# A change to a kernel

A Trainium2 kernel in raw Bass. Each change is traced through the code before it is run; then its result is given, and at the end why.

## The inputs

From the reference program:

~~~python
D_MODEL = 1024
BATCH = 1
SEQ = 256
DEPTH = 2
CHUNK = 64
N_A = DEPTH // 2
N_B = DEPTH - N_A
HGRN_EXPAND = 128
HGRN_HEADS = D_MODEL // 128
HGRN_FDIM = HGRN_HEADS * HGRN_EXPAND
HGRN_VDIM = D_MODEL // HGRN_HEADS
DIFF_HEADS = D_MODEL // 128
DIFF_HEAD_DIM = D_MODEL // DIFF_HEADS // 2
Q_BLOCK = 128
REL_BUCKETS = 32
REL_MAX_DIST = 128
D_FF = 4 * D_MODEL
EPS = 1e-6
NEG_INF = -1e30
DEPTH_2 = 1
PLE_DIM = 256
MIX_WIDTH = D_MODEL
ATTN_WIDTH = MIX_WIDTH // 2
CONV_WIDTH = MIX_WIDTH - ATTN_WIDTH
V_DIM = 64
NOPE_DIM = 64
ROPE_DIM = 32
N_ATTN_HEADS = ATTN_WIDTH // V_DIM
Q_RANK = D_MODEL // 4
KV_RANK = D_MODEL // 4
N_CONV_GROUPS = 8
CONV_K = 3
IN_COLS = Q_RANK + KV_RANK + ROPE_DIM + 3 * CONV_WIDTH
D_FF_2 = ((8 * D_MODEL // 3 + 255) // 256) * 256
ROPE_THETA = 10000.0
_drawn_inputs = setup_inputs
def setup_inputs(seed=0):
    out = dict(first_inputs(seed))
    for name, value in second_inputs(seed + 1).items():
        if name != "x":
            out[name + "_2"] = value
    return out
def setup_inputs(seed=0):
    import zlib
    import numpy as np
    out = dict(_drawn_inputs(seed))
    spreads = {}
    factors = {'b_norm_pre': 3.206,
     'q_norm_2': 8.0,
     'kv_norm_2': 3.491,
     'attn_group_norm_2': 3.529,
     'conv_group_norm_2': 3.605,
     'ffn_post_norm_2': 3.006,
     'ple_norm_2': 4.9}
    for name, (base, spread) in spreads.items():
        noise = np.random.default_rng([zlib.crc32(name.encode()), seed]).standard_normal(out[name].shape)
        drawn = base * np.exp(spread * noise) if base else spread * noise
        out[name] = __import__('jax').numpy.asarray(drawn.astype(out[name].dtype))
    for name, factor in factors.items():
        out[name] = (out[name] * factor).astype(out[name].dtype)
    return out
~~~

## The kernel

This version passes the check below. Parts that the changes do not touch are left out, as marked.

~~~python
import math
from contextlib import ExitStack
import numpy as np
import concourse.bass as bass
from concourse import mybir
F32 = mybir.dt.float32
F32R = mybir.dt.float32r
I32 = mybir.dt.int32
U32 = mybir.dt.uint32
ALU = mybir.AluOpType
ACT = mybir.ActivationFunctionType
AX = mybir.AxisListType
P = 128
D = 1024
S = 256
KT = D // P
# ... lines 17 to 20 left out
AH = 8
NOPE, ROPE, VD = 64, 32, 64
QD = NOPE + ROPE
RANK = D // 4
CONV = 512
# ... lines 26 to 38 left out
T_FREQ = T_SCAN + 2 * S
T_SIGN = T_FREQ + 1
T_BUCKET = T_SIGN + 1
REL = 512
TABLE_COLS = T_BUCKET + REL
# ... lines 44 to 75 left out
V_ATT, V_CNV, V_Q, V_KV2, V_GATE, V_SUBLN = 104, 108, 112, 114, 116, 117
N_VEC = 118
V_CONVW = N_VEC
# ... lines 79 to 87 left out
UNIT0, PAIR0, COPY0 = {}, {}, {}
_u = _p = _c = 0
for _name, _per, _pairs in STREAM:
    UNIT0[_name], PAIR0[_name], COPY0[_name] = _u, _p, _c
    _u += _per * _pairs if _per else 1
    _p += _pairs
    _c += _pairs - TOKEN_MAJOR.get(_name, 0)
N_UNITS = _u
# ... lines 96 to 103 stand in the diff
    NORM[_name], SQ0[_name] = _n, _s
    _s += _pairs
SQ_PAIRS = dict(NORM_LIST)
XS_LIST = [("x", 4), ("hgrn", 4), ("m0", 4), ("kv", 4), ("b", 4), ("attn", 4), ("m1", 4), ("mix", 4),
           ("cq", 1), ("ckv", 1), ("p", 1), ("att", 2), ("conv", 2), ("f", 4), ("last", 4)]
XS0, XN0 = {}, {}
# ... lines 110 to 116 left out
def layered_kernel(nc, a, out):
    ctx = ExitStack()
    with ctx:
# ... lines 120 to 123 left out
        def sb(name, shape, dt=F32):
            size = 4 * int(np.prod(shape[1:]))
            t = sb_at(name, shape, dt, top[0])
            top[0] += (size + 63) // 64 * 64
            return t
# ... lines 129 to 132 left out
        xs = sb("xs", [P, KT, 2 * S], F32R)
# ... lines 134 to 140 left out
        rstd2 = sb("rstd2", [P, S])
        fold = sb("fold", [P, S])
        rcol = sb("rcol", [P, 2])
        row_pick = sb("row_pick", [P, HEADS, P])
        table = sb("table", [P, TABLE_COLS])
        vec = sb("vec", [P, N_VEC + N_VEC2 + KT])
        vrow_pre = sb("vrow_pre", [KT, P])
# ... lines 148 to 155 stand in the diff
        cos = sb("cos", [P, S])
        sin = sb("sin", [P, S])
        smax = sb("smax", [P, 4, 2])
        ssum = sb("ssum", [P, 4, 2])
        srec = sb("srec", [P, 4, 2])
        scol = sb("scol", [P, 4, 2])
        arena = top[0]
        end = [arena]
        def over(name, shape, dt, at):
            size = 4 * int(np.prod(shape[1:]))
            assert arena + at + size <= nc.sbuf_usable_end, (name, arena + at + size, nc.sbuf_usable_end)
            end[0] = max(end[0], arena + at + size)
            return sb_at(name, shape, dt, arena + at)
        K8 = KT * S * 4
        hq = over("hq", [P, HEADS, S], F32, 0)
        hk = over("hk", [P, HEADS, S], F32, K8)
        hb = over("hb", [P, HEADS, S], F32, 2 * K8)
        hg = over("hg", [P, HEADS, S], F32, 3 * K8)
        hv = over("hv", [P, 2, D], F32, 4 * K8)
        lvl_d = over("lvl_d", [P, 2, HEADS * S], F32, 5 * K8)
# ... lines 176 to 181 stand in the diff
        aq = [over("aq0", [P, HEADS, S], F32, 2 * K8), over("aq1", [P, HEADS, S], F32, 3 * K8)]
        xs_b = over("xs_b", [P, KT, 2 * S], F32R, 4 * K8)
        hankel = over("hankel", [P, 2 * HEADS, S], F32, 6 * K8)
        prob = over("prob", [P, 4, 2, S], F32, 8 * K8)
        attn = over("attn", [P, 4, S], F32, 9 * K8)
        attn_t = over("attn_t", [P, 2, 2, S], F32, 9 * K8 + 4096)
        zc = over("zc", [P, 4, S], F32, 0)
        zr = over("zr", [P, S], F32, K8 // 2)
        cb = over("cb", [P, 4, S], F32, K8)
        cc = over("cc", [P, 4, S], F32, K8 + K8 // 2)
        cx = over("cx", [P, 4, S], F32, 2 * K8)
        cy = over("cy", [P, 4, S], F32, 2 * K8 + K8 // 2)
        lq = over("lq", [P, AH, S], F32, 3 * K8)
        lk = over("lk", [P, AH, S], F32, 4 * K8)
        lv = over("lv", [P, 2, AH * VD], F32, 5 * K8)
        lo_attn = over("lo_attn", [P, 4, S], F32, 5 * K8 + K8 // 2)
        xs_s = over("xs_s", [P, 6, 2 * S], F32R, 6 * K8)
        prow = over("prow", [P, 2, 2 * P], F32, 7 * K8 + K8 // 2)
        pcol = over("pcol", [P, 2, S], F32, 8 * K8 - 2048)
# ... lines 201 to 207 stand in the diff
        rel_dram = nc.dram_tensor("rel_rows", [16, REL], F32, kind="Internal").ap()
        def sem(name):
            return ctx.enter_context(nc.semaphore(name))
        raw_in = [sem(f"raw_in{i}") for i in range(SLOTS)]
        hi_ready = sem("hi_ready")
        lo_ready = sem("lo_ready")
        w_used = sem("w_used")
        small_ready = sem("small_ready")
        pair_copied = sem("pair_copied")
        pair_summed = sem("pair_summed")
        sq_ready = sem("sq_ready")
        sq_used = sem("sq_used")
        ms_ready = sem("ms_ready")
# ... lines 221 to 225 left out
        xn_ready = sem("xn_ready")
        xs_hi = sem("xs_hi")
# ... lines 228 to 266 left out
        attn_ready, attn_turned, attn_copied = sem("attn_ready"), sem("attn_turned"), sem("attn_copied")
        hankel_done = sem("hankel_done")
        kr_sum = sem("kr_sum")
        l_ready = sem("l_ready")
        lo_taken = sem("lo_taken")
        y_ready = sem("y_ready")
# ... lines 273 to 299 left out
        def _(sp):
# ... lines 301 to 305 left out
            def load(name, i, j, part, src, cols=QCOLS):
# ... lines 307 to 310 left out
                turn = g0 // SLOTS + reg * (stepu // 2)
                wait(sp, lo_ready, SLOTS * turn - SLOTS + s + 1)
# ... lines 313 to 315 left out
                sp.dma_start(dst, src).then_inc(raw_in[s], 16)
            def rows(w, row, nk, col, ncol):
                return w[bass.ds(row, nk * P), bass.ds(col, ncol)].rearrange("(k p) n -> p k n", p=P)
            def square(name, w, n_units, col0=0, peel=0):
                def body(i):
                    for j in range(2):
                        for part in range(2):
                            load(name, (2, i), j, part, rows(w, 4 * P * part, 4, 256 * (2 * i + j) + col0, 256))
                times(sp, n_units // 2, body, peel)
# ... lines 325 to 342 left out
            w_in2 = a["w_in_2"][0]
            for j in range(5):
                for part in range(2):
                    if j < 2:
                        src, cols = rows(w_in2, 4 * P * part, 4, 256 * j, 256), 1024
                    elif j == 2:
                        src, cols = rows(w_in2, 4 * P * part, 4, 2 * RANK, ROPE), 4 * ROPE
                    else:
                        src, cols = rows(w_in2, 4 * P * part, 4, 2 * RANK + ROPE + 256 * (j - 3), 256), 1024
                    load("in2", (2, 0), j, part, src, cols)
            for part in range(2):
                load("uq", (2, 0), 0, part, a["w_uq_2"][0][part * P:(part + 1) * P, :], AH * QD)
            for part in range(2):
                load("ukv", (2, 0), 0, part, a["w_ukv_2"][0][part * P:(part + 1) * P, :])
# ... lines 357 to 363 stand in the diff
            def gate_up(i):
                for j, w in enumerate((a["w_gate_2"][0], a["w_up_2"][0])):
                    for part in range(2):
                        load("gu", (2, i), j, part, rows(w, 4 * P * part, 4, 256 * i, 256))
            times(sp, 11, gate_up)
            def down2(i):
# ... lines 370 to 383 left out
        def _(pe):
            mm = nc.tensor.matmul
            def quantum(s, kt0, nk, last_kt, x, kind, pset, kk0=0):
                hi, lo = w_hi[:, s, :].rearrange("p (k n) -> p k n", k=4), w_lo[:, s, :].rearrange("p (k n) -> p k n", k=4)
                for kk in range(kk0, kk0 + nk):
                    kt = kt0 + kk
                    first, last = kt == 0, kt == last_kt
                    for n in range(2):
                        bank = 2 * pset + n
# ... lines 393 to 407 left out
            def first_two(name, x, waits, mid=None):
                u, p = UNIT0[name], PAIR0[name]
                pe.wait_ge(pair_summed, p)
                for b, k2 in ((0, 0), (1, 0), (0, 1), (1, 1), (0, 2), (0, 3), (1, 2), (1, 3)):
# ... lines 412 to 420 left out
                    if b == 0 and k2 % 2:
                        o.then_inc(w_used, 1)
                    elif (b, k2) == (1, 3):
                        o.then_inc(w_used, 2)
            def stream(name, x, kinds=("feat",), per=1, pairs=4, body_pairs=2, peel=0, last_kt=KT - 1, waits=None,
                       mid=None, two=False):
                peel = max(peel, int(two))
                u0, p0 = UNIT0[name], PAIR0[name]
                if mid is not None:
                    peel = max(peel, 1)
                def body(i):
# ... lines 432 to 434 left out
                    for b in range(body_pairs):
                        pr = i * body_pairs + b + p0
                        pset = (p0 + b) % 2
                        wait(pe, pair_summed, pr - 1)
# ... lines 439 to 465 left out
            def sums(name):
                wait(pe, ms_ready, NORM[name])
                for j in range(SQ_PAIRS[name]):
                    sum_pair(name, j)
# ... lines 470 to 532 left out
            def one_pair(name, j, kind, x, waits=None):
                u, p = UNIT0[name] + j, PAIR0[name] + j
                wait(pe, pair_summed, p - 1)
                for part in range(2):
                    pe.wait_ge(lo_ready, 2 * u + part + 1)
                    if waits is not None:
                        waits(4 * part, 4)
                    quantum((2 * u + part) % SLOTS, 4 * part, 4, KT - 1, x, kind, p % 2).then_inc(w_used, 1)
# ... lines 541 to 556 left out
            for j in range(4):
                wait(pe, o_copied, j - 1)
                for t in range(2):
                    hd, at = 2 * j + t, t * S
                    v0 = hv[:, 0, hd * P:(hd + 1) * P]
                    v1 = hv[:, 1, hd * P:(hd + 1) * P]
                    bank = B5 + j % 2
# ... lines 564 to 568 left out
            pe.wait_ge(pair_summed, PAIR0["g"] + 4)
            pe.wait_ge(picks_ready, 1)
            spread_heads("gate")
            pe.wait_ge(xn_ready, XN0["hgrn"] + 4)
            stream("a_out", xs, waits=xs_wait("hgrn"), two=True)
            sums("a_post")
            stream("up0", xs, pairs=16, waits=xs_wait("m0"), mid=lambda: sums("m0_pre"), two=True)
# ... lines 576 to 587 left out
            stream("k", xs, waits=xs_wait("kv"), mid=kv_sums, two=True)
# ... lines 589 to 593 left out
            def scores(c):
                hd, qt = c // 2, c % 2
                wait(pe, prob_ready, c - 3)
                keys = S if qt else P
# ... lines 598 to 602 left out
            def turn(c, banks):
                qt = c % 2
                pe.wait_ge(attn_ready, c + 1)
                wait(pe, attn_copied, c + 1 - len(banks))
                for kt in range(qt + 1):
                    o = nc.tensor.transpose(ps[:, banks[c % len(banks)], kt * P:(kt + 1) * P],
                                            attn[:, c % 4, kt * P:(kt + 1) * P], ident)
                o.then_inc(attn_turned, 1)
            def values(hd, c, v):
                pe.wait_ge(attn_copied, c + 1)
                if c < 16:
                    pe.wait_ge(o_copied, 4 + hd // 2)
                elif hd > 1:
                    pe.wait_ge(lo_taken, hd // 2)
# ... lines 617 to 631 left out
            pe.wait_ge(ms_ready, NORM["sub"])
# ... lines 633 to 641 left out
            pe.wait_ge(xn_ready, XN0["attn"] + 4)
            stream("b_out", xs, waits=xs_wait("attn"), two=True)
            sums("b_post")
            stream("up1", xs, pairs=16, waits=xs_wait("m1"), mid=lambda: sums("m1_pre"), two=True)
            stream("down1", us, per=4, waits=us_wait(16), last_kt=FF // P - 1)
            sums("m1_post")
# ... lines 648 to 656 stand in the diff
                    o = nc.tensor.transpose(ps[:, B7, t * S + m * P:t * S + (m + 1) * P],
                                            prow[:, m, t * P:(t + 1) * P], ident)
            o.then_inc(p_turned, 1)
            def short(name, x, xi, outs, xs_name):
                u, p0 = UNIT0[name], PAIR0[name]
                pe.wait_ge(xs_ready, XS0[xs_name] + 1)
                pe.wait_ge(lo_ready, 2 * u + 2)
                for j, (kind, cols) in enumerate(outs):
                    pe.wait_ge(pair_summed, p0 + j - 1)
                    for n in range(2):
                        bank = 2 * ((p0 + j) % 2) + n
                        for kt in range(2):
                            s, rows_ = (2 * u + kt) % SLOTS, P
                            xk = x[:, xi + kt, :]
                            if kind == "feat":
                                c0, c1 = cols[n]
                                rows_ = c1 - c0
                                mm(ps[0:rows_, bank, :], w_hi[:, s, c0:c1], xk, start=(kt == 0), stop=False)
                                if kt == 0:
                                    o = mm(ps[0:rows_, bank, 0:S], w_lo[:, s, c0:c1], xk[:, 0:S], start=False, stop=False)
                                else:
                                    o = mm(ps[0:rows_, bank, 0:S], w_lo[:, s, c0:c1], xk[:, 0:S], start=False, stop=True)
                            else:
                                c0, c1 = cols
                                xh, xl = xk[:, n * P:(n + 1) * P], xk[:, S + n * P:S + (n + 1) * P]
                                mm(ps[:, bank, 0:c1 - c0], xh, w_hi[:, s, c0:c1], start=(kt == 0), stop=False)
                                mm(ps[:, bank, 0:c1 - c0], xh, w_lo[:, s, c0:c1], start=False, stop=False)
                                o = mm(ps[:, bank, 0:c1 - c0], xl, w_hi[:, s, c0:c1], start=False, stop=(kt == 1))
                    if j < len(outs) - 1:
                        o.then_inc(small_ready, 1)
                    else:
                        o.then_inc(w_used, 2)
            tiles = [("feat", [(2 * j * P, (2 * j + 1) * P), ((2 * j + 1) * P, (2 * j + 2) * P)]) for j in range(4)]
            short("uq", xs_s, 0, tiles, "cq")
# ... lines 691 to 726 stand in the diff
            sums("mix_post")
            stream("gu", xs, pairs=22, waits=xs_wait("f"), mid=lambda: sums("f_pre"), two=True)
            stream("down2", us, per=3, waits=us_wait(32), last_kt=FF2 // P - 1)
            sums("f_post")
            stream("pg", xs, waits=xs_wait("last"), two=True)
            pe.wait_ge(pg_mul, 4)
# ... lines 733 to 740 left out
        def _(act):
            fn = nc.scalar.activation
            chain = [0]
            def link(ins):
                chain[0] += 1
                ins.then_inc(act_chain, 1)
                act.wait_ge(act_chain, chain[0])
            act.dma_start(table[:, 0:T_LEVEL], a["tables"][:, 0:T_LEVEL]).then_inc(tab_in, 16)
            def hi(unit, reg=0, stepu=0, part=0):
# ... lines 750 to 756 left out
                wait(act, w_used, g0 + 1 - SLOTS + reg * (2 * stepu))
# ... lines 758 to 781 left out
            def copy_second(pair_i, ready_sem, ready, pset, free, scale=1.0, rows_=P):
                wait(act, ready_sem, ready)
                wait(act, pair_summed, free)
                o = fn(tmp[0:rows_, pset, :, :], ps[0:rows_, 2 * pset:2 * pset + 2, S:2 * S], ACT.Copy, scale=scale)
                o.then_inc(pair_copied, 1)
            def steps(name, per=1, pairs=4, body_pairs=2, peel=0, post=None, copies=True, scale=1.0, root_of=None):
                u0, p0 = UNIT0[name], PAIR0[name]
# ... lines 789 to 804 left out
            def squares(name, src, ready_sem, ready, pairs=None, rows_src=None):
                s0 = SQ0[name]
                for j in range(SQ_PAIRS[name] if pairs is None else pairs):
                    square(name, j, src[:, 2 * j:2 * j + 2, :], ready_sem, ready + j + 1)
            def square(name, j, src, ready_sem, ready):
                s0 = SQ0[name]
                k = (s0 + j) % 4
                if ready_sem is not None:
                    act.wait_ge(ready_sem, ready)
                wait(act, sq_used, s0 + j - 3)
                fn(sq[:, 2 * k:2 * k + 2, :], src, ACT.Square).then_inc(sq_ready, 1)
            def root(name):
                act.wait_ge(ms_ready, NORM[name] + 1)
                link(fn(guess[:, :], ms[:, :], ACT.Ln))
                fn(guess[:, :], guess[:, :], ACT.Exp, scale=-0.5).then_inc(guess_ready, 1)
# ... lines 820 to 859 left out
            def one(name, j, copies=True, scale=1.0):
                u, p = UNIT0[name] + j, PAIR0[name] + j
                hi(u + 2, part=0)
                if copies:
                    copy_second(None, w_used, 2 * (u + 1), p % 2, p - 1, scale)
                hi(u + 2, part=1)
# ... lines 866 to 943 left out
            def deep_to_mo(name, per, post_name, folds=None):
                u0, p0 = UNIT0[name], PAIR0[name]
# ... lines 946 to 976 left out
            def softmax_exp(c, maps, scale):
                act.wait_ge(max_ready, c + 1)
                keys = S if c % 2 else P
                for m in range(maps):
                    bank = c % 4 if maps == 2 else B5 + c % 2
# ... lines 982 to 984 left out
            def turned(c, banks):
                act.wait_ge(attn_turned, c + 1)
                hd, qt = c // 2, c % 2
                if hd % 8 >= 2:
                    n = (hd % 8) // 2
                    act.wait_ge(o_ready if hd % 2 else head_done, (4 * (1 + (c >= 16)) if hd % 2 else 4 * (c >= 16)) + n)
                fn(attn_t[:, hd % 2, 0:qt + 1, qt * P:(qt + 1) * P],
                   ps[:, banks[c % len(banks)], 0:(qt + 1) * P].rearrange("p (k q) -> p k q", q=P), ACT.Copy)\
                    .then_inc(attn_copied, 1)
# ... lines 994 to 1010 left out
            def narrow_high(xname, src, dst):
                act.wait_ge(xn_ready, XN0[xname] + 1)
                fn(dst, src, ACT.Copy).then_inc(xs_hi, 1)
            one("in2", 0)
            root("mix_pre")
            one("in2", 1)
# ... lines 1017 to 1066 stand in the diff
                if j == 0:
                    root("ple")
                square("mix_post", j, mo[:, 2 * j:2 * j + 2, :], pair_summed, PAIR0["out2"] + j + 1)
            residual("mix_post", "f_pre", 4, V_F_PRE)
            u0, p0 = UNIT0["gu"], PAIR0["gu"]
            def gu_body(i):
                for b in range(2):
# ... lines 1074 to 1082 left out
                    else:
                        act.wait_ge(u_ready, i + 33)
                        fn(us[:, bass.ds(2 * i, 2), 0:S], mo[:, 4:6, :], ACT.Copy).then_inc(u_hi, 1)
# ... lines 1086 to 1089 left out
            for j in range(4):
                wait_h(act, 5, j)
                fn(xs[:, 2 * j:2 * j + 2, 0:S], h[:, 2 * j:2 * j + 2, :], ACT.Copy).then_inc(xs_hi, 1)
# ... lines 1093 to 1096 left out
            for m in range(2):
                act.wait_ge(row_turned, 2 * m + 1)
                fn(rowbuf[:, m, 0:512], ps[:, 4 + 2 * m, :], ACT.Copy).then_inc(row_copied[m], 1)
        @block.vector
        def _(dve):
            v = nc.vector
            chain = [0]
            def link(ins):
                chain[0] += 1
                ins.then_inc(dve_chain, 1)
                dve.wait_ge(dve_chain, chain[0])
            def lo(unit, reg=0, stepu=0, part=0):
# ... lines 1109 to 1115 left out
                raw, hi, dst = w_raw[:, s, :], w_hi[:, s, :].bitcast(F32), w_lo[:, s, :]
# ... lines 1117 to 1145 left out
            def total(pset, dst, rows_=P, scale=None):
                src = ps[0:rows_, 2 * pset:2 * pset + 2, 0:S]
# ... lines 1148 to 1150 left out
            def one(name, j, dst, take=None):
                u, p = UNIT0[name] + j, PAIR0[name] + j
                lo(u + 2, part=0)
                dve.wait_ge(pair_copied, COPY0[name] + j + 1)
                if take is None:
                    total(p % 2, dst).then_inc(pair_summed, 1)
                else:
                    take(p % 2)
                lo(u + 2, part=1)
            def one_r(name, j, dst, done=None, pre=None, rows_=P, scale=None, low_late=False):
                u, p = UNIT0[name] + j, PAIR0[name] + j
                lo(u + 2, part=0)
                if pre is not None:
                    lo(u + 2, part=1)
                    pre()
                dve.wait_ge(pair_copied, COPY0[name] + j + 1)
                total(p % 2, dst, scale=scale).then_inc(pair_summed, 1)
                dve.wait_ge(pair_summed, p + 1)
                o = v.tensor_tensor(dst, dst, rstd2x(), ALU.mult)
                if done is not None:
                    o.then_inc(done, 1)
                if pre is None and not low_late:
                    lo(u + 2, part=1)
# ... lines 1174 to 1187 left out
            def norm(name, width, dst=None, told=False):
                dst = rstd if dst is None else dst
                dve.wait_ge(sq_used, SQ0[name] + SQ_PAIRS[name])
                v.tensor_scalar(ms[:, :], ps[:, NS, 0:S], 1.0 / width, EPS, ALU.mult, ALU.add).then_inc(ms_ready, 1)
                dve.wait_ge(guess_ready, NORM[name] + 1)
                link(v.scalar_tensor_tensor(step[:, :], ms[:, :], -0.5, guess[:, :], ALU.mult, ALU.mult))
                link(v.tensor_tensor(step[:, :], step[:, :], guess[:, :], ALU.mult))
                o = v.scalar_tensor_tensor(dst[:, :], step[:, :], 1.5, guess[:, :], ALU.add, ALU.mult)
                if told:
                    o.then_inc(rstd_ready, 1)
                    told_count[0] += 1
                    dve.wait_ge(rstd_ready, told_count[0])
                else:
                    link(o)
# ... lines 1202 to 1205 left out
            def weigh(dst, src, wcol, tile, r=None):
                r = rstd if r is None else r
                return v.scalar_tensor_tensor(dst[:, tile, :], src[:, tile, :], vec[:, wcol + tile:wcol + tile + 1],
                                              r[:, :], ALU.mult, ALU.mult)
            def low(xname, j, src, dst, sj=None, dj=None):
                k = XS0[xname] + j
                sj = j if sj is None else sj
                dj = j if dj is None else dj
                dve.wait_ge(xs_hi, k + 1)
                v.tensor_tensor(dst[:, 2 * dj:2 * dj + 2, S:2 * S], src[:, 2 * sj:2 * sj + 2, :],
                                dst[:, 2 * dj:2 * dj + 2, 0:S].bitcast(F32), ALU.subtract).then_inc(xs_ready, 1)
# ... lines 1217 to 1222 left out
            def post(name, wcol, r, xname=None, wnext=None):
                norm(name, D)
                for j in range(4):
                    weigh(mo, mo, wcol, 2 * j)
                    o = weigh(mo, mo, wcol, 2 * j + 1)
                    if j == 0:
                        link(o)
                        v.tensor_tensor(h[:, 0:2, :], h[:, 0:2, :], mo[:, 0:2, :], ALU.add).then_inc(h_head, 1)
# ... lines 1231 to 1239 left out
            for g in range(4):
# ... lines 1241 to 1243 left out
                if g == 1:
                    dve.wait_ge(pre_turned, 1)
                    v.tensor_copy(vec[:, V_A_PRE:V_A_PRE + KT], ps[:, 3, 0:KT]).then_inc(pre_ready, 1)
# ... lines 1247 to 1259 left out
            def small_work():
                dve.wait_ge(vec_turned, 1)
                v.tensor_copy(vec[:, 0:V_A_PRE], ps[:, B5, 0:V_A_PRE]).then_inc(vec_ready, 1)
# ... lines 1263 to 1273 left out
            def small_work2():
# ... lines 1275 to 1278 left out
                v.tensor_scalar(small[:, 32:40], small[:, 16:24], -1.0, 1.0, ALU.mult, ALU.add).then_inc(lb_ready, 1)
# ... lines 1280 to 1285 left out
            def angles():
# ... lines 1287 to 1301 left out
                v.tensor_scalar(ang[:, 3, :], ang[:, 1, :], -1.0, math.pi / 2, ALU.mult, ALU.add).then_inc(ang_ready, 1)
            for j in range(4):
                one_r("q", j, hq[:, 2 * j:2 * j + 2, :], done=q_raw, pre=first_norm if j == 0 else None)
                if j == 1:
                    small_work()
                if j == 2:
# ... lines 1308 to 1314 stand in the diff
                pr = slice(2 * j, 2 * j + 2)
                dve.wait_ge(f_ln, j + 1)
                link(v.scalar_tensor_tensor(log_f[:, pr, :], hg[:, pr, :], 0.0, ta[:, pr, :], ALU.min, ALU.subtract))
                v.tensor_tensor(hk[:, pr, :], log_f[:, pr, :], hg[:, pr, :], ALU.subtract).then_inc(f_dif, 1)
                link(v.tensor_tensor(log_f[:, pr, :], log_f[:, pr, :], tb[:, pr, :], ALU.add))
                v.tensor_tensor_scan(hb[:, pr, :].rearrange("p a b -> p (a b)"), table[:, T_SCAN:T_SCAN + 2 * S],
# ... lines 1321 to 1363 left out
            def level_take(n):
                if n == N_LEVELS:
                    for quad in range(2):
                        c = 4 * n + quad
                        dve.wait_ge(lvl_scored, c + 1)
                        v.tensor_copy(acc0[:, 4 * quad:4 * quad + 4, P:S],
                                      ps[:, NS + c % 4, :].rearrange("p (h t) -> p h t", h=4)).then_inc(lvl_taken, 1)
# ... lines 1371 to 1398 left out
            def head_norms(name, xname, wcol, told):
                norm(name, P, dst=rstd2, told=True)
                for j in range(4):
                    pr = slice(2 * j, 2 * j + 2)
# ... lines 1403 to 1426 left out
            def up(name, first, pre_name):
                u0, p0, c0 = UNIT0[name], PAIR0[name], COPY0[name]
# ... lines 1429 to 1464 left out
            for j in range(4):
                def take(pset, j=j):
# ... lines 1467 to 1470 left out
                    o.then_inc(pair_summed, 1)
                    dve.wait_ge(pair_summed, PAIR0["bq"] + j + 1)
# ... lines 1473 to 1479 left out
            def row_max(c, maps):
                dve.wait_ge(scores_ready, c + 1)
                keys = S if c % 2 else P
                k = c % 4
                if maps == 2:
                    src = ps[:, c % 4, :].rearrange("p (m t) -> p m t", m=2)
                    link(v.tensor_reduce(scol[:, k, :], src[:, :, 0:keys], AX.X, ALU.max))
                    v.tensor_scalar(smax[:, k, :], scol[:, k, :], -1.0, None, ALU.mult).then_inc(max_ready, 1)
                else:
                    link(v.tensor_reduce(scol[:, k, 0:1], ps[:, B5 + c % 2, 0:keys], AX.X, ALU.max))
                    v.tensor_scalar(smax[:, k, 0:1], scol[:, k, 0:1], -QD ** -0.5, None, ALU.mult).then_inc(max_ready, 1)
            def combine(c):
                dve.wait_ge(prob_ready, c + 1)
                keys = S if c % 2 else P
# ... lines 1494 to 1496 left out
                p0, p1 = prob[:, c % 4, 0, 0:keys], prob[:, c % 4, 1, 0:keys]
# ... lines 1498 to 1511 left out
            product_to_mo("down1", per=4, folds=1)
            post("m1_post", V_M1_POST, 3, "mix", V_MIX_PRE)
            one_r("in2", 0, zc[:, 0:2, :], done=zc_ready, pre=lambda: norm("mix_pre", D))
            one_r("in2", 1, zc[:, 2:4, :], done=zc_ready)
            def take_kr(pset):
                v.tensor_tensor(zr[:, :], ps[:, 2 * pset, 0:S], tmp[:, pset, 0, :], ALU.add).then_inc(pair_summed, 1)
# ... lines 1518 to 1530 stand in the diff
                    o = v.scalar_tensor_tensor(zc[:, t0 + t, :], zc[:, t0 + t, :], vec[:, wcol + t:wcol + t + 1],
                                               rstd2[:, :], ALU.mult, ALU.mult)
                o.then_inc(xn_ready, 1)
# ... lines 1534 to 1561 stand in the diff
            dve.wait_ge(small_ready, n_short)
            p = PAIR0["ukv"] + 4
            v.tensor_copy(lv[:, :, 0:S], ps[:, 2 * (p % 2):2 * (p % 2) + 2, 0:S]).then_inc(pair_summed, 1)
# ... lines 1565 to 1586 stand in the diff
                k = c % 4
                link(v.reciprocal(srec[:, k, 0:1], ssum[:, k, 0:1]))
                dve.wait_ge(attn_turned, c - 3)
                v.tensor_scalar(attn[:, k, 0:keys], prob[:, k, 0, 0:keys], srec[:, k, 0:1], None, ALU.mult)\
                    .then_inc(attn_ready, 1)
            def take_heads(j):
                dve.wait_ge(o_ready, 8 + j + 1)
                src = ps[:, B7, :].rearrange("p (a b) -> p a b", a=2)
                for t in range(2):
# ... lines 1596 to 1633 stand in the diff
                    weigh(ple, ple, V_PLE, t)
            for j in range(4):
                u, p = UNIT0["out2"] + j, PAIR0["out2"] + j
                lo(u + 2, part=0)
                lo(u + 2, part=1)
                if j == 0:
                    ple_norm()
                dve.wait_ge(pair_copied, COPY0["out2"] + j + 1)
                total(p % 2, mo[:, 2 * j:2 * j + 2, :]).then_inc(pair_summed, 1)
            post("mix_post", V_MIX_POST, 4, "f", V_F_PRE)
            u0, p0, c0 = UNIT0["gu"], PAIR0["gu"], COPY0["gu"]
            def gu_body(i):
                for b in range(2):
# ... lines 1647 to 1654 left out
                    total(pset, x).then_inc(pair_summed, 1)
                    dve.wait_ge(pair_summed, p0 + b + 1 + i * 2)
# ... lines 1657 to 1673 left out
            for j in range(4):
                one("pg", j, mo[:, 2 * j:2 * j + 2, :])
                dve.wait_ge(pair_summed, PAIR0["pg"] + j + 1)
                dve.sem_inc(pg_sum, 1)
                dve.wait_ge(pg_sig, j + 1)
                pr = slice(2 * j, 2 * j + 2)
                link(v.tensor_tensor(mo[:, pr, :], mo[:, pr, :], ple[:, pr, :], ALU.mult))
                v.tensor_tensor(h[:, pr, :], h[:, pr, :], mo[:, pr, :], ALU.add).then_inc(pg_mul, 1)
# ... lines 1682 to 1685 left out
        def _(pool):
            g = nc.gpsimd
            row = 0
            for name, which, n in VEC_ROWS:
                src = a[name] if which is None else a[name][which]
                pool.dma_start(vrow[row:row + n, :], src.rearrange("(a b) -> a b", b=P)).then_inc(vec_in, 16)
# ... lines 1692 to 1694 left out
            pool.dma_start(table[:, T_LEVEL:], a["tables"][:, T_LEVEL:]).then_inc(tab2_in, 16)
# ... lines 1696 to 1704 left out
            g.tensor_copy(row_pick[:, :, :], table[:, T_IDENT:T_IDENT + HEADS]
                          .rearrange("p (h a) -> p h a", a=1).broadcast_to([P, HEADS, P])).then_inc(picks_ready, 1)
# ... lines 1707 to 1721 left out
            def add(r):
                for j in range(1, 4):
                    pool.wait_ge(scaled, 3 * r + j)
                    pr = slice(2 * j, 2 * j + 2)
# ... lines 1726 to 1770 left out
~~~

## The check

Each version is built for the chip and then run in the instruction-level simulator with its race detector on. The run must end, and the outputs must be finite and agree with the reference within bounds. A version can fail by a data race, a semaphore race, a deadlock, NaN or inf, wrong values, a read of memory that it has not written, or a refusal by the build. The simulator fills memory that was never written with NaN and refuses most reads of bytes that still belong to an earlier tile. The race detector takes semaphore waits and drains, with what follows from them, as order. Queue order serves between TensorE's matmuls and transposes, except in the row-tile case below; on another engine it does not order a compute instruction's write after an earlier compute instruction's read, whatever the distance. It also counts as data races, when nothing orders them, two engines on one PSUM bank and 32-partition quadrant, reads included; two matmuls from different row tiles of one tiling mode into one bank and quadrant; and two Pool instructions in which different Q7 cores both read or both write the same 16 partitions, the cores being counted from each operand's start partition. A wait on an engine's compute instruction covers its earlier compute instructions. Most reads of SBUF or PSUM bytes last written under another tensor's name are refused, padding included.

## Change 1, to the kernel above

~~~diff
--- before.py
+++ after.py
@@ -96,8 +96,8 @@
 SLOTS = 4
 QCOLS = 1024
 NORM_LIST = [("x", 4), ("gate", 4), ("a_post", 4), ("m0_pre", 4), ("m0_post", 4), ("kv_b", 4), ("sub", 4),
-             ("b_post", 4), ("m1_pre", 4), ("m1_post", 4), ("mix_pre", 4), ("cq", 1), ("ckv", 1), ("att", 2),
-             ("conv", 2), ("ple", 4), ("mix_post", 4), ("f_pre", 4), ("f_post", 4)]
+             ("b_post", 4), ("m1_pre", 4), ("m1_post", 4), ("mix_pre", 4), ("cq", 1), ("ckv", 1), ("conv", 2),
+             ("att", 2), ("ple", 4), ("mix_post", 4), ("f_pre", 4), ("f_post", 4)]
 NORM, SQ0 = {}, {}
 _s = 0
 for _n, (_name, _pairs) in enumerate(NORM_LIST):
@@ -148,8 +148,6 @@
         vrow = sb("vrow", [N_VEC, P])
         vrow2 = sb("vrow2", [N_VEC2, P])
         small = sb("small", [P, 64])
-        lam_rows = sb("lam_rows", [P, 256])
-        lam_prod = sb("lam_prod", [P, 128])
         lam_cols = sb("lam_cols", [P, 8])
         relb = sb("relb", [32, 16])
         relv = sb("relv", [16, REL])
@@ -176,6 +174,8 @@
         lvl_m = over("lvl_m", [P, 2, HEADS * S], F32, 7 * K8)
         acc0 = over("acc0", [P, HEADS, S], F32, 9 * K8)
         acc1 = over("acc1", [P, HEADS, P], F32, 10 * K8)
+        lam_rows = over("lam_rows", [P, 256], F32, 4 * K8)
+        lam_prod = over("lam_prod", [P, 128], F32, 4 * K8 + 1024)
         us = over("us", [P, FF // P, 2 * S], F32R, 0)
         ak = over("ak", [P, HEADS, S], F32, 0)
         av = over("av", [P, 2, D], F32, K8)
@@ -201,7 +201,7 @@
         rot = over("rot", [P, 2, S], F32, K8 // 2 + 1024)
         pos_i = over("pos_i", [P, S], I32, 8 * K8)
         ang = over("ang", [P, 4, S], F32, 8 * K8 + 1024)
-        ple = over("ple", [P, KT, S], F32, 9 * K8)
+        ple = over("ple", [P, KT, S], F32, 10 * K8)
         rowbuf = over("rowbuf", [P, 2, D], F32, 0)
         ps = ctx.enter_context(nc.psum_tensor("ps", [P, 8, 512], F32))
         NS, B5, B6, B7 = 4, 5, 6, 7
@@ -357,7 +357,7 @@
             for j in range(4):
                 for part in range(2):
                     load("cx", (2, 0), j, part,
-                         rows(w_in2, 4 * P * part, 4, 2 * RANK + ROPE + 256 * (j + 2), 256))
+                         rows(w_in2, 4 * P * part, 4, 2 * RANK + ROPE + 256 * (2, 4, 3, 5)[j], 256))
             for part in range(2):
                 load("ple", (2, 0), 0, part, a["w_ple_proj_2"][0][part * P:(part + 1) * P, :])
             square("out2", a["w_out_2"][0], 4)
@@ -648,9 +648,8 @@
             first_two("in2", xs, xs_wait("mix"), lambda: sums("mix_pre"))
             for j in range(2, 5):
                 one_pair("in2", j, "feat", xs)
-                if j == 3:
-                    sums("cq")
-            sums("ckv")
+                if j < 4:
+                    sums(("cq", "ckv")[j - 2])
             pe.wait_ge(p_in, 16)
             for t in range(2):
                 for m in range(2):
@@ -691,36 +690,37 @@
             keys = [("feat", [(2 * j * NOPE, (2 * j + 1) * NOPE), ((2 * j + 1) * NOPE, (2 * j + 2) * NOPE)])
                     for j in range(4)]
             short("ukv", xs_s, 2, keys + [("tok", (AH * NOPE + S * j, AH * NOPE + S * (j + 1))) for j in range(2)], "ckv")
+            one_pair("cx", 0, "feat", xs)
             pe.wait_ge(l_ready, 1)
             def scores2(c):
                 hd, qt = c // 2, c % 2
                 wait(pe, prob_ready, 16 + c - 1)
                 bank = B5 + c % 2
                 keys = S if qt else P
-                q_ap = lq[0:QD, hd, qt * P:(qt + 1) * P]
+                q_ap = lq[:, hd, qt * P:(qt + 1) * P]
                 if qt:
-                    mm(ps[:, bank, 0:P], q_ap, lk[0:QD, hd, 0:P], start=True, stop=True)
+                    mm(ps[:, bank, 0:P], q_ap, lk[:, hd, 0:P], start=True, stop=True)
                 mm(ps[:, bank, keys - P:keys], ident, table[:, T_CAUSAL:T_CAUSAL + P], start=True, stop=False)
-                mm(ps[:, bank, keys - P:keys], q_ap, lk[0:QD, hd, keys - P:keys], start=False, stop=True)\
+                mm(ps[:, bank, keys - P:keys], q_ap, lk[:, hd, keys - P:keys], start=False, stop=True)\
                     .then_inc(scores_ready, 1)
             def values2(hd):
                 values(hd, 16 + 2 * hd + 1, [lv[:, m, (hd // 2) * P:(hd // 2 + 1) * P] for m in range(2)])
             scores2(0)
             scores2(1)
-            pe.wait_ge(ms_ready, NORM["att"])
+            pe.wait_ge(ms_ready, NORM["conv"])
             for c in range(16):
-                if c % 4 == 0:
-                    one_pair("cx", c // 4, "feat", xs)
-                turn(16 + c, (NS,))
                 if c + 2 < 16:
                     scores2(c + 2)
+                if c % 4 == 1 and c < 12:
+                    one_pair("cx", c // 4 + 1, "feat", xs)
+                turn(16 + c, (NS,))
                 if c % 2 == 0 and c:
                     values2(c // 2 - 1)
             values2(7)
+            pe.wait_ge(attn_copied, 32)
+            sums("conv")
+            sums("att")
             short("ple", xs_s, 4, tiles, "p")
-            pe.wait_ge(attn_copied, 32)
-            sums("att")
-            sums("conv")
             def m_wait(kt0, nk):
                 pe.wait_ge(xs_ready, XS0["att"] + (kt0 + nk) // 2)
             stream("out2", xs, waits=m_wait, mid=lambda: sums("ple"), two=True)
@@ -1017,50 +1017,51 @@
             square("cq", 0, zc[:, 0:2, :], zc_ready, 1)
             one("in2", 2)
             square("ckv", 0, zc[:, 2:4, :], zc_ready, 2)
+            root("cq")
             one("in2", 3)
-            root("cq")
             narrow_high("cq", zc[:, 0:2, :], xs_s[:, 0:2, 0:S])
+            root("ckv")
             one("in2", 4)
-            root("ckv")
             narrow_high("ckv", zc[:, 2:4, :], xs_s[:, 2:4, 0:S])
             narrow_high("p", pcol[:, :, :], xs_s[:, 4:6, 0:S])
             shorts = [0]
+            def short_copy(name, j, last, rows_=P):
+                if not last:
+                    shorts[0] += 1
+                copy_second(None, w_used if last else small_ready, 2 * (UNIT0[name] + 1) if last else shorts[0],
+                            (PAIR0[name] + j) % 2, PAIR0[name] + j - 1, rows_=rows_)
             def short(name, pairs, rows_=P, tok=0):
-                p0 = PAIR0[name]
                 for j in range(pairs):
-                    last = j == pairs + tok - 1
-                    if not last:
-                        shorts[0] += 1
-                    if last:
-                        copy_second(None, w_used, 2 * (UNIT0[name] + 1), (p0 + j) % 2, p0 + j - 1, rows_=rows_)
-                    else:
-                        copy_second(None, small_ready, shorts[0], (p0 + j) % 2, p0 + j - 1, rows_=rows_)
+                    short_copy(name, j, j == pairs + tok - 1, rows_)
                 shorts[0] += max(tok - 1, 0)
                 for part in range(2):
                     hi(UNIT0[name] + 2, part=part)
             short("uq", 4)
             short("ukv", 4, NOPE, tok=2)
+            one("cx", 0)
             scale2 = QD ** -0.5
             softmax_exp(16, 1, scale2)
             softmax_exp(17, 1, scale2)
             for c in range(16):
-                if c % 4 == 0:
-                    one("cx", c // 4)
-                turned(16 + c, (NS,))
                 if c + 2 < 16:
                     softmax_exp(18 + c, 1, scale2)
-            short("ple", 4)
+                if c % 4 == 1 and c < 12:
+                    one("cx", c // 4 + 1)
+                turned(16 + c, (NS,))
+                if c in (5, 13):
+                    k = c // 8
+                    square("conv", k, cy[:, 2 * k:2 * k + 2, :], y_ready, k + 1)
             for j in range(2):
                 square("att", j, lo_attn[:, 2 * j:2 * j + 2, :], lo_taken, 2 * j + 2)
-            squares("conv", cy, y_ready, 0)
+            root("conv")
             root("att")
-            for j in range(2):
-                act.wait_ge(xn_ready, XN0["att"] + j + 1)
-                fn(xs[:, 2 * j:2 * j + 2, 0:S], lo_attn[:, 2 * j:2 * j + 2, :], ACT.Copy).then_inc(xs_hi, 1)
-            root("conv")
-            for j in range(2):
-                act.wait_ge(xn_ready, XN0["conv"] + j + 1)
-                fn(xs[:, 4 + 2 * j:6 + 2 * j, 0:S], cy[:, 2 * j:2 * j + 2, :], ACT.Copy).then_inc(xs_hi, 1)
+            for j in range(4):
+                short_copy("ple", j, j == 3)
+                src, name = (lo_attn, "att") if j < 2 else (cy, "conv")
+                act.wait_ge(xn_ready, XN0[name] + j % 2 + 1)
+                fn(xs[:, 2 * j:2 * j + 2, 0:S], src[:, 2 * (j % 2):2 * (j % 2) + 2, :], ACT.Copy).then_inc(xs_hi, 1)
+            for part in range(2):
+                hi(UNIT0["ple"] + 2, part=part)
             squares("ple", ple, pair_summed, PAIR0["ple"])
             for j in range(4):
                 one("out2", j)
@@ -1308,7 +1309,8 @@
                     angles()
             small_work2()
             dve.wait_ge(rope_ready, 1)
-            v.tensor_scalar(sin[:, :], sin[:, :], table[:, T_SIGN:T_SIGN + 1], None, ALU.mult)
+            link(v.tensor_scalar(sin[:, :], sin[:, :], table[:, T_SIGN:T_SIGN + 1], None, ALU.mult))
+            v.tensor_copy(sin[NOPE:QD, :], cos[NOPE:QD, :])
             ta, tb = lvl_d[:, 0, :].rearrange("p (h t) -> p h t", h=HEADS), lvl_d[:, 1, :].rearrange("p (h t) -> p h t", h=HEADS)
             log_f = lvl_m[:, 0, :].rearrange("p (h t) -> p h t", h=HEADS)
             def f_mid(j):
@@ -1518,13 +1520,6 @@
                 dve.wait_ge(pair_summed, PAIR0["in2"] + 3)
                 link(v.tensor_tensor(zr[:, :], zr[:, :], rstd[:, :], ALU.mult))
             one("in2", 2, None, take_kr)
-            one_r("in2", 3, cb[:, 0:2, :])
-            hr, sr = slice(NOPE, QD), slice(QD, P)
-            link(v.tensor_tensor(rot[sr, 0, :], zr[sr, :], sin[sr, :], ALU.mult))
-            link(v.tensor_tensor(rot[hr, 0, :], zr[hr, :], cos[hr, :], ALU.mult))
-            link(v.tensor_copy(rot[hr, 1, :], rot[sr, 0, :]))
-            link(v.tensor_tensor(rot[hr, 0, :], rot[hr, 0, :], rot[hr, 1, :], ALU.add))
-            v.tensor_copy(lk[hr, :, :], rot[hr, 0:1, :].broadcast_to([ROPE, AH, S]))
             def narrow(name, t0, wcol, dj):
                 norm(name, RANK, dst=rstd2)
                 for t in range(2):
@@ -1534,28 +1529,31 @@
                 dve.wait_ge(xn_ready, XN0[name] + 1)
                 low(name, 0, zc, xs_s, t0 // 2, dj)
             narrow("cq", 0, V_Q, 0)
+            one_r("in2", 3, cb[:, 0:2, :])
+            narrow("ckv", 2, V_KV2, 1)
             one_r("in2", 4, cb[:, 2:4, :])
-            narrow("ckv", 2, V_KV2, 1)
+            hr, sr, both = slice(NOPE, QD), slice(QD, P), slice(NOPE, P)
+            link(v.tensor_tensor(zr[both, :], zr[both, :], sin[both, :], ALU.mult))
+            link(v.tensor_copy(rot[hr, 1, :], zr[sr, :]))
+            link(v.tensor_tensor(rot[hr, 0, :], zr[hr, :], rot[hr, 1, :], ALU.add))
+            for r in (hr, sr):
+                v.tensor_copy(lk[r, :, :], rot[hr, 0:1, :].broadcast_to([ROPE, AH, S]))
             dve.wait_ge(p_turned, 1)
             v.tensor_copy(pcol[:, :, :], ps[:, B7, :].rearrange("p (a b) -> p a b", a=2)).then_inc(xn_ready, 1)
             dve.wait_ge(xn_ready, XN0["p"] + 1)
             low("p", 0, pcol, xs_s, 0, 2)
-            def short(name, j, dst, rows_=P, link_it=False):
+            def short(name, j, dst, rows_=P):
                 dve.wait_ge(pair_copied, COPY0[name] + j + 1)
                 total((PAIR0[name] + j) % 2, dst, rows_).then_inc(pair_summed, 1)
             for j in range(4):
-                short("uq", j, lq[:, 2 * j:2 * j + 2, :])
+                q = lq[:, 2 * j:2 * j + 2, :]
+                short("uq", j, q)
+                dve.wait_ge(pair_summed, PAIR0["uq"] + j + 1)
+                v.tensor_tensor(q[both, :, :], q[both, :, :],
+                                sin[both, :].rearrange("p (a t) -> p a t", a=1).broadcast_to([P - NOPE, 2, S]),
+                                ALU.mult)
             for part in range(2):
                 lo(UNIT0["uq"] + 2, part=part)
-            dve.wait_ge(pair_summed, PAIR0["uq"] + 4)
-            for j in range(4):
-                pr = slice(2 * j, 2 * j + 2)
-                cs = cos[hr, :].rearrange("p (a t) -> p a t", a=1).broadcast_to([ROPE, 2, S])
-                sn = sin[sr, :].rearrange("p (a t) -> p a t", a=1).broadcast_to([ROPE, 2, S])
-                v.tensor_tensor(lq[sr, pr, :], lq[sr, pr, :], sn, ALU.mult)
-                link(v.tensor_tensor(lq[hr, pr, :], lq[hr, pr, :], cs, ALU.mult))
-                link(v.tensor_copy(rot[hr, :, :], lq[sr, pr, :]))
-                v.tensor_tensor(lq[hr, pr, :], lq[hr, pr, :], rot[hr, :, :], ALU.add)
             for j in range(4):
                 short("ukv", j, lk[0:NOPE, 2 * j:2 * j + 2, :], NOPE)
             n_short = 3 + 5
@@ -1565,22 +1563,25 @@
             dve.wait_ge(w_used, 2 * (UNIT0["ukv"] + 1))
             p += 1
             v.tensor_copy(lv[:, :, S:2 * S], ps[:, 2 * (p % 2):2 * (p % 2) + 2, 0:S]).then_inc(pair_summed, 1)
+            dve.wait_ge(pair_summed, PAIR0["ukv"] + 6)
+            dve.sem_inc(l_ready, 1)
             for part in range(2):
                 lo(UNIT0["ukv"] + 2, part=part)
-            dve.wait_ge(pair_summed, PAIR0["ukv"] + 6)
-            dve.sem_inc(l_ready, 1)
-            def conv():
-                link(v.tensor_tensor(cx[:, :, :], cx[:, :, :], cc[:, :, :], ALU.mult))
-                for t in range(4):
-                    def tap(k, t=t):
-                        return vec[:, V_CONVW + 4 * k + t:V_CONVW + 4 * k + t + 1]
-                    link(v.tensor_scalar(cy[:, t, :], cx[:, t, :], tap(0), None, ALU.mult))
-                    for k in (1, 2):
-                        link(v.scalar_tensor_tensor(cy[:, t, k:S], cx[:, t, 0:S - k], tap(k), cy[:, t, k:S],
-                                                    ALU.mult, ALU.add))
-                    o = v.tensor_tensor(cy[:, t, :], cy[:, t, :], cb[:, t, :], ALU.mult)
-                    if t % 2:
-                        o.then_inc(y_ready, 1)
+            def conv(j):
+                pr = slice(2 * j, 2 * j + 2)
+                link(v.tensor_tensor(cx[:, pr, :], cx[:, pr, :], cc[:, pr, :], ALU.mult))
+                for k in range(3):
+                    for t in (2 * j, 2 * j + 1):
+                        tap = vec[:, V_CONVW + 4 * k + t:V_CONVW + 4 * k + t + 1]
+                        if k == 0:
+                            o = v.tensor_scalar(cy[:, t, :], cx[:, t, :], tap, None, ALU.mult)
+                        else:
+                            o = v.scalar_tensor_tensor(cy[:, t, k:S], cx[:, t, 0:S - k], tap, cy[:, t, k:S],
+                                                       ALU.mult, ALU.add)
+                    link(o)
+                v.tensor_tensor(cy[:, pr, :], cy[:, pr, :], cb[:, pr, :], ALU.mult).then_inc(y_ready, 1)
+            def cx_pair(j):
+                one_r("cx", j, (cc, cx)[j % 2][:, 2 * (j // 2):2 * (j // 2) + 2, :])
             def weights2(c):
                 dve.wait_ge(prob_ready, c + 1)
                 keys = S if c % 2 else P
@@ -1596,38 +1597,39 @@
                     r = slice(64 * t, 64 * t + 64)
                     o = v.tensor_copy(lo_attn[r, j, :], src[r, t, :])
                 o.then_inc(lo_taken, 1)
+            def mix_low(j):
+                name, src = ("att", lo_attn) if j < 2 else ("conv", cy)
+                dve.wait_ge(xn_ready, XN0[name] + j % 2 + 1)
+                low(name, j % 2, src, xs, j % 2, j)
+            cx_pair(0)
             row_max(16, 1)
             row_max(17, 1)
             for c in range(16):
                 weights2(16 + c)
-                if c % 4 == 0:
-                    one_r("cx", c // 4, (cc, cx)[c // 8][:, 2 * (c // 4 % 2):2 * (c // 4 % 2) + 2, :])
                 if c + 2 < 16:
                     row_max(18 + c, 1)
+                if c % 4 == 1 and c < 12:
+                    cx_pair(c // 4 + 1)
+                if c in (3, 11):
+                    conv(c // 8)
                 if c % 4 == 2 and c >= 6:
                     take_heads((c - 6) // 4)
-            conv()
             take_heads(3)
+            norm("conv", CONV)
+            norm("att", CONV, dst=rstd2)
             for j in range(4):
                 short("ple", j, ple[:, 2 * j:2 * j + 2, :])
+                for t in (2 * j, 2 * j + 1):
+                    if j < 2:
+                        o = weigh(lo_attn, lo_attn, V_ATT, t, rstd2)
+                    else:
+                        o = weigh(cy, cy, V_CNV, t - 4)
+                o.then_inc(xn_ready, 1)
+                if j:
+                    mix_low(j - 1)
+            mix_low(3)
             for part in range(2):
                 lo(UNIT0["ple"] + 2, part=part)
-            norm("att", CONV, dst=rstd2)
-            for j in range(2):
-                for t in (2 * j, 2 * j + 1):
-                    o = weigh(lo_attn, lo_attn, V_ATT, t, rstd2)
-                o.then_inc(xn_ready, 1)
-            dve.wait_ge(xn_ready, XN0["att"] + 2)
-            for j in range(2):
-                low("att", j, lo_attn, xs)
-            norm("conv", CONV, dst=rstd2)
-            for j in range(2):
-                for t in (2 * j, 2 * j + 1):
-                    o = weigh(cy, cy, V_CNV, t, rstd2)
-                o.then_inc(xn_ready, 1)
-            dve.wait_ge(xn_ready, XN0["conv"] + 2)
-            for j in range(2):
-                low("conv", j, cy, xs, j, j + 2)
             def ple_norm():
                 norm("ple", D)
                 for t in range(KT):
~~~

### Trace

1. Diff inventory.
- NORM_LIST: conv before att, so NORM and SQ0 move.
- lam_rows/lam_prod go from `sb` to the arena at 4*K8.
- ple goes from 9*K8 to 10*K8.
- SP: cx column order becomes (2,4,3,5).
- PE: sums("cq") and sums("ckv") move earlier; cx 0 precedes the scores; scores2 contracts 128 rows; cx 1..3 at c=1,5,9; sums conv, then att, then the ple product.
- ACT: roots and squares move; short_copy is split out; xs copies interleave with ple.
- DVE: sin rows 64..95 take cos; narrows, rope, conv, cx_pair, norms and mix_low are reordered.

2. NORM order. With NORM(conv)=n, att=n+1. PE runs sums conv then att, ACT squares conv 0,1 then att 0,1, ACT roots conv then att, and DVE norms conv then att. All four agree. Could the sq ring stall, since conv squares are taken at c=5 and 13 but summed after the loop? Let s=SQ0(conv). The waits are s-3, s-2, then for att s-1 and s. The count is s once ckv is summed, so none blocks.

3. lam buffers. 1024+512 bytes at 4*K8, inside hv and later xs_b and lk. The printed DVE work on q has `small_work()` at j==1, with `small_work2()` before the f work. The lam DMA and reads are in left-out lines, as is hv's first write; no printed line writes 4*K8 before q. rowbuf covers 0..K8, pos_i starts at 8*K8 and ang at 8*K8 + 1024. Nothing printed shows an overlap in time.

4. ple: K8 = 8*256*4 = 8192, so it covers 10*K8..11*K8. attn_t ends at 9*K8+4096+4096 = 10*K8, so no overlap. acc1 has 4096 bytes at 10*K8 and belongs to the HGRN phase. The arena end goes from at least 10.5*K8 to 11*K8: at most 4096 more, against 1536 removed below the arena, so at most +2560. The total cannot be formed, because several `sb` lines are left out.

5. Rope tables. `link(v.tensor_scalar(sin...))` completes before `tensor_copy(sin[NOPE:QD], cos[NOPE:QD])`. Rows 64..95 hold cos and rows 96..127 signed sin. The old code read cos only at hr and sin only at sr. Key: zr[both]*sin[both], then row 96..127 is moved to rot[hr,1], added, and copied to lk[hr] and lk[sr]. Query: rows are q*cos and qswap*sin. Over 128 rows the score is nope + (q cos + qswap sin)·k, the old value. lq's 128 rows come from the 128-column tiles; lk's rows are 0..63 from ukv and 64..127 from the copies, so none is unwritten. Two-input operands start at partition 64 together. Each rope link precedes its reader, and the q multiply waits on pair_summed. `pair_summed >= PAIR0["ukv"]+6` before `sem_inc(l_ready)` covers the earlier DVE writes.

6. in2 phase, a possible cycle. DVE stands in narrow("cq") until xs_hi, which ACT gives after one("in2",3). That needs PE's pair 3: lo of unit 3 came in DVE's in2 1, and pair_summed already includes pair 2. Its hi(unit 5) needs w_used of unit 3 and a raw load gated by lo of unit 3. Both hold. sums("cq") before pair 3 needs the square, issued before one("in2",3). For narrow("ckv"), root("ckv") follows narrow_high cq; DVE reaches the norm after one_r 3; then one("in2",4) needs only PE pair 4, whose lo came in kr's turn. No cycle.

7. rstd2. Does one_r 3, now after narrow cq, multiply by the wrong root? rstd2x() is left out, but old one_r 4 and all cx pairs already ran after norm("cq", dst=rstd2), and new cx pairs run in the same state as the old. rstd keeps mix_pre until norm("conv"), after the last cx_pair at c=9. Rewriting rstd2 in ckv follows a wait on xn_ready that covers cq's reads.

8. cx data. j=0: cols 2 → cc 0:2. j=1: cols 4 → cx 0:2. j=2: cols 3 → cc 2:4. j=3: cols 5 → cx 2:4. This is the old content.

9. cx 0 schedule. Call ukv's unit V; cx0 is V+1. lo(V+1) follows uq on DVE and hi(V+1) ends ACT's short("uq"). p = PAIR0(ukv)+6, and `wait(pe, pair_summed, p - 1)` frees the same-parity banks after the first v pair. ACT short("ukv") supplies hi(V+2), DVE lo(V+2) after l_ready. ACT one("cx",0) and DVE cx_pair(0) both precede the scores work they gate. No wait points backwards.

10. Loop.
- c=0: PE scores2(2) waits prob_ready 17, given by softmax_exp(16); then turn(16).
- c=1: PE scores2(3), cx1, turn(17); ACT exp(19), one cx1, turned(17); DVE weights2(17), row_max(19), cx_pair(1). The orders match. cx1 needs pair_summed = cx0's base, cx2 at c=5 needs cx_pair(0), and cx3 at c=9 needs cx_pair(1).
- c=6: PE values2(2) waits lo_taken 1; DVE take_heads(0) needs o_ready 9 from values2(1) at c=4, and row_max(24) needs scores2(8), issued before the values. It closes.
- c=14, 15: no new scores; take_heads(2) needs head 5, issued at c=12. values2(7) needs lo_taken 3.

Banks: scores use 5 and 6, each rewritten after prob_ready; turn uses NS after attn_copied; cx uses 0..3.

11. conv. Is cx visible to conv(0) at c=3? The multiply of cx_pair(1) ran at c=1, and weights2(18)'s `link(v.reciprocal(...))` waits on a later DVE instruction, which covers it. conv(1) at c=11 follows c=9's pair, with links at c=10. Inside, each k ends with link on the second tile, covering the first; the tap index 4k+t is unchanged. ACT squares at c=5 and 13 wait y_ready 1 and 2, given at c=3 and 11.

12. Tail. PE waits attn_copied 32, so ACT has left NS; sums("att") waits ms_ready NORM(att), so norm conv has read NS. conv uses rstd, att rstd2; weigh's default is rstd for cy. ms is rewritten after guess_ready, and guess after ms_ready. DVE j=0: ple total, weigh att 0. j=1: weigh att 1, mix_low(0), whose xs_hi ACT gives after short_copy 0. j=2, 3: cy, then mix_low(1), (2), and (3) after the loop. xn_ready and xs_hi orders are att, att, conv, conv, as XS_LIST has them. small_ready: 3+5 = 8, then ple 9..11; the last copy waits w_used. ACT's first write to xs follows one("cx",3)'s wait on w_used, so PE has finished reading it. DVE's low writes follow xs_hi. out2_1's hi and lo follow the ple copies, and PE's ple product needs neither.

13. Weighing. No fault was followed to a failure. The riskiest new access is the 128-row score contraction; it is closed by `for r in (hr, sr)` filling lk and by the both-row multiply on lq. Remaining uncertainty lies in at most 2560 further bytes of arena and the unseen lam reads. The forecast is a pass.

Verdict before the run: it passes the check (chance of passing: 82 in 100).

### Result

The version passed the check.

## Why change 1 passed

A near version deadlocked:

~~~text
DeadlockException: Deadlock detected!
simulate(): machine quiescent with 19 timeline(s) still parked — deadlock:
  core 0 I-4093: parked on SemWait { wait: SyncWait { sync_type: semaphore, id: 112, ant_name: Some("ms_ready"), wait_mode: sem_ge_imm, wait_value: Some(14), wait_reg: None }, receive_overhead_ns: 12 }
  core 0 I-6521: parked on SemWait { wait: SyncWait { sync_type: semaphore, id: 184, ant_name: Some("max_ready"), wait_mode: sem_ge_imm, wait_value: Some(19), wait_reg: None }, receive_overhead_ns: 8 }
[cut]
~~~

From that version to this one:

~~~diff
--- before.py
+++ after.py
@@ -708,5 +708,5 @@
             scores2(0)
             scores2(1)
-            pe.wait_ge(ms_ready, NORM["att"])
+            pe.wait_ge(ms_ready, NORM["conv"])
             for c in range(16):
                 if c + 2 < 16:
~~~

The place that could most easily have broken is the wait before the latent-attention loop, `pe.wait_ge(ms_ready, NORM["conv"])`. From NORM_LIST, conv is 13 and att is 14. Each `norm` raises `ms_ready` once, so 13 is reached when `narrow("ckv", 2, V_KV2, 1)` has read bank NS. That happens before the loop, and it is what the first `turn(16, (NS,))` needs before it overwrites that bank.

With the reordered list, the near version's `NORM["att"]` asks for 14. The fourteenth increment comes from `norm("conv", CONV)`, which the vector engine issues after its own loop. That loop needs PE's scores first. Parked before the loop, PE has issued only `scores2(0)` and `scores2(1)`, so `row_max(18, 1)` lacks its scores and `softmax_exp(18, 1, scale2)` lacks its maximum.

The message names both ends: a wait for `ms_ready` at 14, and one for `max_ready` at 19, which is `act.wait_ge(max_ready, c + 1)` with c = 18. It does not print the vector engine's wait; `scores_ready` at 19 is the likely link.

The deciding rule comes from the code: a wait placed before work may not count an increment that follows that work. Before the change att stood at 13 itself, so the same text asked for 13.

The trace in hindsight. The forecast was right. Step 2 gave the order that decides the case, conv = n and att = n+1, and steps 10 and 12 placed the loop ahead of the conv norm. But no step put a number on the gate before the loop, though the hunk edits it: step 10 begins at `c=0` as if PE were already past it. The gate asks for 13, supplied by ckv's norm. Steps 3, 4 and 7 rested partly on left-out lines: the lam accesses, the space total and `rstd2x`. The pass settles those doubts for the build and the simulator; a chip run is not run.

To carry over. When entries of a list that numbers semaphore milestones are swapped, recompute every wait that uses an index from it, and check that the instruction supplying that count is issued before the work the wait holds back.
